# Two-layer trunk: spatial gating, biased attention, conv module, convolutional feed-forward

A Trainium2 kernel in Tile, and a series of changes to it. Each change is traced through the code, then its result is given.

The kernel runs 1024 tokens of width 1024 as two halves of 512. It computes gated and attention branches, then per half an output projection, feed-forward blocks with a three-tap token convolution, a 31-tap convolution module and layer norms. Most fp32 matmul operands are split into a high and a low part, and `mm3` sums three matmuls of the parts in PSUM; ScalarE does activations and rounding, VectorE and GpSimd the elementwise work, and the sync queue the transfers. From `fp` on, the stages are Python generators that `go` and `mix` advance step by step, so the step counts fix the order in which instructions are written in the code. Tiles live in tagged slots (`"u"`, `"d"` and `"c"` have 2, 4 and 2 PSUM slots; `wr`, `wh` and `wl` have 3 each), and dependencies between tile accesses are ordered automatically. The feed-forward of the second half takes its two missing tokens from `hal`, which the first half's `up` steps fill.

## The inputs

The reference program's inputs, by name, type and shape:

~~~text
x: float32 [1, 1024, 1024]
rel_table: float32 [32, 8]
ab_w_in: float32 [1, 1024, 2328]
ab_sgu_ln_g: float32 [1, 512]
ab_sgu_ln_b: float32 [1, 512]
ab_sgu_w: float32 [1, 8, 128, 128]
ab_sgu_b: float32 [1, 8, 128]
ab_cmp_pe_k: float32 [1, 32, 64]
ab_cmp_w1_k: float32 [1, 2048, 128]
ab_cmp_w2_k: float32 [1, 128, 64]
ab_cmp_pe_v: float32 [1, 32, 64]
ab_cmp_w1_v: float32 [1, 2048, 128]
ab_cmp_w2_v: float32 [1, 128, 64]
ab_w_out: float32 [1, 1024, 1024]
c_w_in: float32 [1, 1024, 2048]
c_b_in: float32 [1, 2048]
c_dw_w: float32 [1, 31, 1024]
c_dw_b: float32 [1, 1024]
c_norm_g: float32 [1, 1024]
c_norm_b: float32 [1, 1024]
c_w_out: float32 [1, 1024, 1024]
ffn_w_up: float32 [2, 1024, 5632]
ffn_conv_w: float32 [2, 3, 5632]
ffn_conv_b: float32 [2, 5632]
ffn_w_down: float32 [2, 2816, 1024]
ln_mix_g: float32 [2, 1024]
ln_mix_b: float32 [2, 1024]
ln_ffn_g: float32 [2, 1024]
ln_ffn_b: float32 [2, 1024]
~~~

## The kernel

This version passes the check below.

~~~python
import math
from contextlib import ExitStack
import numpy as np
import concourse.bass as bass
import concourse.tile as tile
from concourse import mybir
from concourse._compat import with_exitstack
F32 = mybir.dt.float32
F32R = mybir.dt.float32r
I32 = mybir.dt.int32
AF = mybir.ActivationFunctionType
OP = mybir.AluOpType
PSUM = bass.MemoryType.PSUM
D = 1024
T = 1024
H = 512
ALPHA = (2 * 2) ** 0.25
EPS = 1e-5
NPAIR = 22
KG = [(0, 8), (8, 16), (16, 22)]
FW = 1152
F2W = 256
VEC = {}
_n = 0
for _name, _w in (("cbin", 16), ("dww", 248), ("dwb", 8), ("cng", 8), ("cnb", 8),
                  ("fw0", 132), ("fb0", 44), ("fw1", 132), ("fb1", 44)):
    VEC[_name] = (_n, _w)
    _n += _w
NVEC = _n
@with_exitstack
def trunk_kernel(ctx, tc, xt, wab, wv, w280, wst, sgub, sgulg, sgulb, pe_k, pe_v, w1k, w1v, w2k, w2v,
                 relt, oneh, ident_in, wout, cwin, cwout, wup, wdn, wlast, vecs, flag, lns, xn, out):
    nc = tc.nc
    pool = lambda name, **k: tc.tile_pool(name=name, bufs=1, reuse_waits="tile", **k)
    const = ctx.enter_context(tc.tile_pool(name="const", bufs=1))
    wp = ctx.enter_context(tc.tile_pool(name="wp", bufs=1))
    ap = ctx.enter_context(tc.tile_pool(name="ap", bufs=1))
    es = ExitStack()
    pe_ = ExitStack()
    ps = pe_.enter_context(pool("ps", space=PSUM))
    def A(tag, dtype=F32, shape=(128, 8, 512), name="A"):
        return ap.tile(list(shape), dtype, name=name, tag=tag, bufs=2)
    def W4(dtype, shape=(128, 1024), name="w", tag="wr"):
        return wp.tile(list(shape), dtype, name=name, tag=tag, bufs={"wr": 3, "wh": 3, "wl": 3}[tag])
    def pss(name="s", shape=(128, 512)):
        return ps.tile(list(shape), F32, name=name, tag="s", bufs=4)
    def psb(name="b", shape=(128, 1024)):
        return ps.tile(list(shape), F32, name=name, tag="b", bufs=2)
    def split(hi, lo, src, leng=None):
        nc.scalar.activation(hi, src, AF.Copy)
        (leng or nc.vector).tensor_tensor(lo, src, hi.bitcast(F32), op=OP.subtract)
    def wload(src, n=1024, leng=None):
        raw = W4(F32, name="wraw")
        wh = W4(F32R, name="wh", tag="wh")
        wl = W4(F32R, name="wl", tag="wl")
        nc.sync.dma_start(raw[:, :n], src)
        nc.scalar.activation(wh[:, :n], raw[:, :n], AF.Copy)
        for c0 in range(0, n, 512):
            c = slice(c0, min(n, c0 + 512))
            (leng or nc.gpsimd).tensor_tensor(wl[:, c], raw[:, c], wh[:, c].bitcast(F32), op=OP.subtract)
        return wh, wl
    def mm3(out_, ah, al, bh, bl, first, last):
        nc.tensor.matmul(out_, ah, bl, start=first, stop=False)
        nc.tensor.matmul(out_, al, bh, start=False, stop=False)
        nc.tensor.matmul(out_, ah, bh, start=False, stop=last)
    def mtile(out_, w, xh, xl, kn=8):
        wh, wl = w
        for k in range(kn):
            s = slice(k * 128, (k + 1) * 128)
            mm3(out_, wh[:, s], wl[:, s], xh[:, k, :], xl[:, k, :], k == 0, k == kn - 1)
    XT = {}
    def load_x(h):
        xh, xl = XT[h] = A("xh", F32R, name="XTh"), A("xl", F32R, name="XTl")
        raw = xp.tile([128, 8, 512], F32, name="xraw", bufs=2)
        cuts = (0, 2, 4, 6, 8) if h else (0, 1, 2, 3, 4, 6, 8)
        for k0, k1 in zip(cuts, cuts[1:]):
            k = slice(k0, k1)
            nc.sync.dma_start(raw[:, k, :], xt[h, :, k, :])
            split(xh[:, k, :], xl[:, k, :], raw[:, k, :])
            yield
    def rev(t_, a, n):
        return t_[:, a + n - 1:(a - 1 if a else None):-1]
    def rstd_of(mv, tmp):
        nc.vector.tensor_scalar(tmp[:, 0:1], mv[:, 1:2], EPS, None, op0=OP.add)
        nc.gpsimd.tensor_tensor(tmp[:, 1:2], tmp[:, 0:1], half, op=OP.pow)
        return tmp[:, 1:2]
    half = const.tile([128, 1], F32, name="half")
    nc.gpsimd.memset(half, -0.5)
    uT = A("z", F32, (128, 4, 1024), name="uT")
    def u_tile(m, w, h):
        p = pss("pu")
        mtile(p, w, *XT[h])
        nc.scalar.activation(uT[:, m, h * H:(h + 1) * H], p, AF.Gelu_apprx_tanh)
    xs = ExitStack()
    xp = xs.enter_context(pool("xraw"))
    x0 = load_x(0)
    wu = [(W4(F32, name="wraw"), W4(F32R, name="wh", tag="wh"), W4(F32R, name="wl", tag="wl")) for _ in range(2)]
    for c0 in (0, 512):
        for m in range(2):
            raw, wh, wl = (t_[:, c0:c0 + 512] for t_ in wu[m])
            nc.sync.dma_start(raw, wab[m][:, c0:c0 + 512])
            split(wh, wl, raw, nc.gpsimd if m else None)
            next(x0)
    for h in range(2):
        for _ in x0 if h == 0 else load_x(1):
            pass
        p = [pss("pu") for _ in range(2)]
        for k in range(8):
            s = slice(k * 128, (k + 1) * 128)
            for m in range(2):
                wh, wl = wu[m][1:]
                xh, xl = (t_[:, k, :] for t_ in XT[h])
                nc.tensor.matmul(p[m], wh[:, s], xh, start=k == 0, stop=False)
                nc.tensor.matmul(p[m], wl[:, s], xh, start=False, stop=False)
                nc.tensor.matmul(p[m], wh[:, s], xl, start=False, stop=k == 7)
        for m in range(2):
            nc.scalar.activation(uT[:, m, h * H:(h + 1) * H], p[m], AF.Gelu_apprx_tanh)
    xs.close()
    ident = const.tile([128, 128], F32, name="ident")
    vec = const.tile([128, NVEC], F32, name="vec")
    V = {n: vec[:, o:o + w] for n, (o, w) in VEC.items()}
    flg = const.tile([128, 1], F32, name="flg")
    def col(n, i):
        return V[n][:, i:i + 1]
    fd = tc.dram_tile([8, FW + F2W], F32, name="fd")
    mixd = tc.dram_tile([8, 128, 1024], F32, name="mixd")
    def tables():
        nc.sync.dma_start(ident, ident_in)
        nc.sync.dma_start(vec, vecs)
        nc.sync.dma_start(flg, flag)
        with pool("tab") as tp:
            rt = tp.tile([33, 8], F32, name="rt")
            nc.sync.dma_start(rt, relt)
            oh = tp.tile([33, FW + F2W], F32, name="oh")
            nc.sync.dma_start(oh, oneh)
            for c0 in range(0, FW + F2W, 512):
                c1 = min(c0 + 512, FW + F2W)
                p = pss("ptab")
                nc.tensor.matmul(p[:8, :c1 - c0], rt, oh[:, c0:c1], start=True, stop=True)
                fs = tp.tile([8, 512], F32, name="fs", bufs=2)
                nc.vector.tensor_scalar(fs[:, :c1 - c0], p[:8, :c1 - c0], -1.0, None, op0=OP.mult)
                nc.sync.dma_start(fd[:, c0:c1], fs[:, :c1 - c0])
    with pool("gm") as gp:
        for m in range(2, 4):
            w = wload(wab[m])
            for h in range(2):
                u_tile(m, w, h)
        wvh = gp.tile([128, 8, 512], F32R, name="wvh")
        wvl = gp.tile([128, 8, 512], F32R, name="wvl")
        for c in range(4):
            raw = W4(F32, (128, 2, 512), name="wvraw")
            nc.sync.dma_start(raw, wv[c])
            split(wvh[:, 2 * c:2 * c + 2, :], wvl[:, 2 * c:2 * c + 2, :], raw, nc.gpsimd)
        wsr = W4(F32, (128, 8, 128), name="wsr")
        nc.sync.dma_start(wsr, wst)
        nc.gpsimd.affine_select(wsr, wsr, pattern=[[0, 8], [1, 128]], compare_op=OP.is_ge, fill=0.0, base=0,
                                channel_multiplier=-1)
        wsh = gp.tile([128, 8, 128], F32R, name="wsh")
        wsl = gp.tile([128, 8, 128], F32R, name="wsl")
        split(wsh, wsl, wsr)
        bT_s = gp.tile([128, 4, 128], F32, name="bTs")
        nc.sync.dma_start(bT_s, sgub)
        lg = gp.tile([128, 512], F32, name="lg")
        lb = gp.tile([128, 512], F32, name="lb")
        for t_, s_ in ((lg, sgulg), (lb, sgulb)):
            nc.sync.dma_start(t_, bass.AP(tensor=s_.tensor, offset=s_.offset, ap=[[0, 128], [1, 512]]))
        tables()
        for c in range(8):
            h, tt = divmod(c, 4)
            xh, xl = XT[h]
            ts = slice(tt * 128, (tt + 1) * 128)
            p = pss("pv")
            for k in range(8):
                mm3(p, xh[:, k, ts], xl[:, k, ts], wvh[:, k, :], wvl[:, k, :], k == 0, k == 7)
            vg = gp.tile([128, 512], F32, name="vg", bufs=2)
            nc.scalar.activation(vg, p, AF.Gelu_apprx_tanh)
            st = gp.tile([128, 6], F32, name="vst", bufs=2)
            mv = gp.tile([128, 2], F32, name="vmv", bufs=2)
            tm = gp.tile([128, 2], F32, name="vtm", bufs=2)
            nc.vector.bn_stats(st, vg)
            nc.vector.bn_aggr(mv, st)
            r = rstd_of(mv, tm)
            nc.vector.tensor_scalar(vg, vg, mv[:, 0:1], r, op0=OP.subtract, op1=OP.mult)
            nc.gpsimd.tensor_tensor(vg, vg, lg, op=OP.mult)
            nc.gpsimd.tensor_tensor(vg, vg, lb, op=OP.add)
            vh = gp.tile([128, 512], F32R, name="vh", bufs=2)
            vl = gp.tile([128, 512], F32R, name="vl", bufs=2)
            split(vh, vl, vg)
            pg = psb("pg", (128, 4, 256))
            for pr in range(4):
                s = slice(pr * 128, (pr + 1) * 128)
                mm3(pg[:, pr, :], vh[:, s], vl[:, s], wsh[:, 2 * pr:2 * pr + 2, :], wsl[:, 2 * pr:2 * pr + 2, :],
                    True, True)
            cs = slice(c * 128, (c + 1) * 128)
            at = gp.tile([128, 4, 128], F32, name="at", bufs=1)
            for hf in range(2):
                r_ = slice(hf * 64, hf * 64 + 64)
                nc.vector.tensor_tensor(at[r_], pg[r_, :, hf * 128:(hf + 1) * 128], bT_s[r_], op=OP.add)
            nc.vector.tensor_tensor(at, at, uT[:, :, cs], op=OP.mult)
            nc.sync.dma_start(mixd[:4, :, cs].rearrange("m p t -> p m t"), at)
    kp = es.enter_context(pool("kv"))
    vcc = kp.tile([128, 2, 128], F32R, name="vcc")
    nc.gpsimd.memset(vcc.bitcast(F32)[64:], 0.0)
    gates = kp.tile([128, 8, 24], F32, name="gates")
    KS = {}
    for n in "sw":
        KS[n] = kp.tile([128, 2, 2, 1088 if n == "s" else 1024], F32R, name="K" + n)
    KX = KS["s"]
    KC, KS["s"] = KX[:, :, :, :64], KX[:, :, :, 64:]
    with pool("cmp") as cp:
        K2 = {}
        for m, pe in ((4, pe_k), (5, pe_v)):
            k2 = K2[m] = cp.tile([128, 2, 2, 1074], F32R, name=f"k2{m}")
            nc.gpsimd.memset(k2[:, :, :, 1057:].bitcast(F32), 0.0)
            w = wload(wab[m])
            per = cp.tile([128, 32], F32, name="per")
            nc.sync.dma_start(per, pe)
            for g in range(2):
                split(k2[:, 0, g, 1025:1057], k2[:, 1, g, 1025:1057], per)
            for h in range(2):
                p = pss("pk")
                mtile(p, w, *XT[h])
                c0 = h * H
                a, b = slice(0, 64), slice(64, 128)
                split(k2[a, 0, 0, c0 + 1:c0 + 513], k2[a, 1, 0, c0 + 1:c0 + 513], p[a])
                split(k2[b, 0, 1, c0:c0 + 512], k2[b, 1, 1, c0:c0 + 512], p[b])
                kf = k2.bitcast(F32)
                lo = max(c0, 1)
                nc.sync.dma_start(kf[b, :, 0, lo:c0 + 512], kf[a, :, 0, lo + 1:c0 + 513])
                if h == 1:
                    nc.sync.dma_start(kf[b, :, 0, H:H + 1], kf[a, :, 0, H + 1:H + 2])
                nc.sync.dma_start(kf[a, :, 1, c0 + 1:c0 + 513], kf[b, :, 1, c0:c0 + 512])
        def keys(i, n):
            w = wload(wab[6 + i])
            K = KS[n]
            for h in range(2):
                p = pss("pk")
                mtile(p, w, *XT[h])
                cs = slice(h * H, (h + 1) * H)
                for g in range(2):
                    a = slice(g * 64, g * 64 + 64)
                    b = slice(64 - g * 64, 128 - g * 64)
                    split(K[a, g, 0, cs], K[a, g, 1, cs], p[a])
                    nc.sync.dma_start(K.bitcast(F32)[b, g, :, cs], K.bitcast(F32)[a, g, :, cs])
        w2t = A("z", F32R, (128, 2, 2, 128), name="w2")
        W2 = {}
        for m, w2 in ((4, w2k), (5, w2v)):
            W2[m] = w2h, w2l = w2t[:, m - 4, 0], w2t[:, m - 4, 1]
            raw = W4(F32, (128, 128), name="w2r")
            nc.sync.dma_start(raw, w2)
            split(w2h, w2l, raw)
        keys(0, "s")
        HID = {}
        for m, w1 in ((4, w1k), (5, w1v)):
            k2 = K2[m]
            p = pss("ph")
            for half_ in range(2):
                wh, wl = wload(w1[half_])
                for i in range(8):
                    rp = half_ * 8 + i
                    s = slice(i * 128, (i + 1) * 128)
                    e = 1 + 2 * rp
                    rh = k2[:, 0, :, e:e + 1041:16]
                    rl = k2[:, 1, :, e:e + 1041:16]
                    mm3(p[:, :132], wh[:, s], wl[:, s], rh, rl, rp == 0, rp == 15)
            bias = cp.tile([128, 1], F32, name="cb", bufs=2)
            nc.vector.tensor_copy(bias, p[:, 64:65])
            hid = cp.tile([128, 2, 64], F32, name="hid")
            nc.scalar.activation(hid, p[:, :132].rearrange("p (g c) -> p g c", c=66)[:, :, :64], AF.Gelu_apprx_tanh,
                                 bias=bias)
            hh = cp.tile([128, 2, 64], F32R, name=f"hh{m}")
            hl = cp.tile([128, 2, 64], F32R, name=f"hl{m}")
            split(hh, hl, hid)
            HID[m] = hh, hl
        keys(1, "w")
        for m, w2 in ((4, w2k), (5, w2v)):
            hh, hl = HID[m]
            w2h, w2l = W2[m]
            p = pss("pc")
            if m == 4:
                mm3(p[:, :128], w2h, w2l, hh, hl, True, True)
                pv_ = p[:, :128].rearrange("p (g c) -> p g c", c=64)
                split(KC[:, :, 0, :], KC[:, :, 1, :], pv_)
            else:
                for g in range(2):
                    mm3(p[:64, g * 64:(g + 1) * 64], hh[:, g, :], hl[:, g, :], w2h[:, :64], w2l[:, :64], True, True)
                    split(vcc[:64, g, :64], vcc[:64, g, 64:], p[:64, g * 64:(g + 1) * 64])
    kp = es.enter_context(pool("kv2"))
    VT = kp.tile([128, 8, 2, 2, 128], F32R, name="VT")
    with pool("qk") as qp:
        wsth = qp.tile([128, 8, 280], F32R, name="w280h")
        wstl = qp.tile([128, 8, 280], F32R, name="w280l")
        QS = {}
        for h in range(2):
            QS[h] = A("xh" if h else "z", F32R, name="QS")
            for m in range(4):
                w = wload(wab[8 + m])
                p = pss("pq")
                mtile(p, w, *XT[h])
                ql = qp.tile([128, 512], F32R, name="ql")
                for e in range(2):
                    a = slice(e * 64, e * 64 + 64)
                    q_ = QS[h][a, 2 * m + e, :]
                    nc.scalar.activation(q_, p[a], AF.Copy, scale=-0.125)
                    nc.vector.scalar_tensor_tensor(ql[a], p[a], -0.125, q_.bitcast(F32), op0=OP.mult, op1=OP.subtract)
                for e in range(2):
                    a = slice(e * 64, e * 64 + 64)
                    b = slice(64 - e * 64, 128 - e * 64)
                    nc.sync.dma_start(QS[h].bitcast(F32)[b, 2 * m + e, :], ql.bitcast(F32)[a])
                if h == 0:
                    c = slice(2 * m, 2 * m + 2)
                    raw = W4(F32, (128, 2, 280), name="wraw")
                    nc.sync.dma_start(raw, w280[m])
                    split(wsth[:, c, :], wstl[:, c, :], raw, nc.gpsimd)
            xh, xl = XT[h]
            for tt in range(4):
                c = 4 * h + tt
                ts = slice(tt * 128, (tt + 1) * 128)
                p = pss("pv")
                for k in range(8):
                    mm3(p[:, :280], xh[:, k, ts], xl[:, k, ts], wsth[:, k, :], wstl[:, k, :], k == 0, k == 7)
                pv_ = p[:, :256].rearrange("p (s g d) -> p s g d", s=2, g=2)
                split(VT[:, c, :, :, :64], VT[:, c, :, :, 64:], pv_)
                nc.scalar.activation(gates[:, c, :], p[:, 256:280], AF.Tanh, scale=0.5)
                nc.vector.tensor_scalar(gates[:, c, :], gates[:, c, :], 1.0, 0.5, op0=OP.add, op1=OP.mult)
    Z = {}
    ST = {}
    def product(lhs, src, kn, done, banks=None):
        for dh in range(2):
            p = banks() if banks and dh == 0 else [psn("d", "pd") for _ in range(4)]
            for b in range((kn + 1) // 2):
                nb = min(2, kn - 2 * b)
                wh, wl = wload(src(dh, b)[:, :nb * 512], nb * 512)
                for tt in range(4):
                    ts = slice(tt * 128, (tt + 1) * 128)
                    for i in range(nb):
                        k = 2 * b + i
                        h_, l_ = lhs(k)
                        s = slice(i * 512, (i + 1) * 512)
                        mm3(p[tt], h_[:, ts], l_[:, ts], wh[:, s], wl[:, s], k == 0, k == kn - 1)
                    if 2 * b + 2 >= kn:
                        done(tt, dh, p[tt])
                yield
    def into(h, first, last):
        z = Z[h]
        if last:
            st = ST[h] = (fp if h else const).tile([128, 4, 2, 6], F32, name="st")
        def f(tt, dh, p):
            zs = z[:, tt, dh * 512:(dh + 1) * 512]
            if first:
                nc.vector.scalar_tensor_tensor(zs, zs, ALPHA, p, op0=OP.mult, op1=OP.add)
            else:
                nc.vector.tensor_tensor(zs, zs, p, op=OP.add)
            if last:
                nc.vector.bn_stats(st[:, tt, dh, :], zs)
        return f
    def mixed(h, m_):
        for k in range(8):
            if h:
                raw = tmp("mraw")
                nc.sync.dma_start(raw, mixd[k, :, H:])
            elif k % 2 == 0:
                raws = W4(F32, (128, 2, 512), name="mraw")
                nc.sync.dma_start(raws, mixd[k:k + 2, :, :H].rearrange("m p t -> p m t"))
            split(*m_[k], raw if h else raws[:, k % 2], None if h else nc.gpsimd)
            if k % 2:
                yield
    def out_proj(h, m_, banks=None):
        Z[h] = A("z", F32, (128, 4, 1024), name="Z")
        for tt in range(4):
            nc.sync.dma_start(Z[h][:, tt, :], xn[h, :, tt, :])
        return product(lambda k: m_[k], lambda dh, b: wout[dh * 4 + b], 8, into(h, True, True), banks)
    def go_banks():
        b = [psb("pd", (128, 2, 512)) for _ in range(2)]
        return [b[i // 2][:, i % 2] for i in range(4)]
    def late(qi):
        if qi == 0:
            mh, ml = A("xh", F32R, name="MTh"), A("xl", F32R, name="MTl")
            m0.extend((mh[:, k, :], ml[:, k, :]) for k in range(8))
            LATE.append(mixed(0, m0))
            next(LATE[0])
            next(LATE[0])
        elif qi == 1:
            for _ in LATE[0]:
                pass
        else:
            if len(LATE) == 1:
                LATE.append(out_proj(0, m0, go_banks))
            next(LATE[1])
    m0 = []
    LATE = []
    pe_.close()
    ps = es.enter_context(pool("ps1", space=PSUM))
    with pool("att") as tp:
        units = [(h, m, qi) for h in range(2) for m in range(4) for qi in range(4)]
        TB = {}
        PT = {}
        def tables_of(h, m):
            nb = 512 * (h + 1)
            B = []
            bcm = tp.tile([128, 2, 120], F32, name="bcm", bufs=2)
            nc.gpsimd.memset(bcm[:, :, :57], 1e30)
            for e in range(2):
                hd = 2 * m + e
                b_ = W4(F32, (128, 1152), name="B")
                nc.sync.dma_start(b_[:, 128:128 + nb], bass.AP(tensor=fd.tensor, offset=fd.offset + hd * (FW + F2W),
                                                               ap=[[1, 128], [1, nb]]))
                B.append(b_)
                nc.gpsimd.tensor_copy(bcm[:, e, 57:88], b_[:, 128:609:16])
                if h == 1:
                    nc.gpsimd.tensor_copy(bcm[:, e, 88:120], b_[:, 624:1121:16])
                    nc.sync.dma_start(b_[:, :128], bass.AP(tensor=fd.tensor, offset=fd.offset + hd * (FW + F2W) + FW,
                                                           ap=[[1, 128], [1, 128]]))
            return B, bcm
        def front(u):
            h, m, qi = units[u]
            g = m // 2
            if qi == 0:
                TB[h, m] = tables_of(h, m)
            B, bcm = TB[h, m]
            qb = 4 * h + qi
            n = 128 * (qb + 1)
            nn = min(n, 512)
            k0 = n - nn
            far = qb >= 4
            nw = 640 if far else nn
            slot = (("xh", "xl", "", "z", "xl"), ("xh", "xl", "", "z", "xl", "z"))[h]
            slot = slot[u % len(slot)] if u < 30 else ("", "z")[u - 30]
            if slot:
                P = A(slot, F32, (128, 2, 1792), name="P")
            else:
                P = tp.tile([128, 2, 1792], F32, name="P")
            nc.gpsimd.memset(P[:, :, 1728:], 0.0)
            mx = tp.tile([128, 2, 3], F32, name="mx", bufs=4)
            sm = tp.tile([128, 2, 3], F32, name="sm", bufs=4)
            for e in range(2):
                hd = 2 * m + e
                q_ = QS[h][:, hd, qi * 128:(qi + 1) * 128]
                def ttr(dst, src, tab, mi, init=1e30):
                    nc.vector.tensor_tensor_reduce(dst, src, tab, 1.0, init, op0=OP.add, op1=OP.min,
                                                   accum_out=mx[:, e, mi:mi + 1])
                def logits(o, K, a, b):
                    nc.tensor.matmul(o, q_, K[:, 0, a:b], start=True, stop=False)
                    nc.tensor.matmul(o, q_, K[:, 1, a:b], start=False, stop=True)
                def ex(i, o, ln_, mi):
                    nc.scalar.activation(P[:, e, o:o + ln_], P[:, e, o:o + ln_], AF.Exp, bias=mx[:, e, mi:mi + 1],
                                         scale=-1.0, accum_out=sm[:, e, i:i + 1])
                Ls = psb("Ls")
                s0, n1 = (0, 512) if qb == 7 else (64, n) if qb < 3 else (544 - n // 2, n // 2 - 32)
                if qb == 7:
                    logits(Ls[:, :512], KS["s"][:, g], 0, 512)
                else:
                    logits(Ls[:, s0 - 64:s0 + n1], KX[:, g], 0, 64 + n1)
                if n > n1:
                    logits(Ls[:, s0 + n1:s0 + n], KS["s"][:, g], n1, n)
                ttr(P[:, e, :n], Ls[:, s0:s0 + n], rev(B[e], 128, n), 1)
                ex(1, 0, n, 1)
                Lw = psb("Lw")
                logits(Lw[:, :nn], KS["w"][:, g], k0, k0 + nn)
                if far:
                    logits(Lw[:, 512:640], KS["w"][:, g], k0 - 128, k0)
                Lc = Ls[:, s0 - 64:s0]
                if qb == 7:
                    Lc = Lw[:, 640:704]
                    logits(Lc, KC[:, g], 0, 64)
                ttr(P[:, e, 1024:1024 + nw], Lw[:, :nw], rev(B[e], 128 + nn - nw, nw), 2)
                ttr(P[:, e, 1664:1728], Lc, rev(bcm[:, e, :], 8 * qb, 64), 0)
                ex(2, 1024, nw, 2)
                ex(0, 1664, 64, 0)
            nc.vector.tensor_scalar(sm, sm, 1e-30, None, op0=OP.max)
            nc.vector.reciprocal(sm, sm)
            nc.vector.tensor_tensor(sm, sm, gates[:, qb, 6 * m:6 * m + 6].rearrange("p (e b) -> p e b", e=2),
                                    op=OP.mult)
            if qb == 0:
                nc.vector.tensor_scalar(sm[:, :, 0:1], sm[:, :, 0:1], flg, None, op0=OP.mult)
            for i, o, ln_ in ((1, 0, n), (2, 1024, nw), (0, 1664, 64)):
                for e in range(2):
                    nc.gpsimd.tensor_scalar(P[:, e, o:o + ln_], P[:, e, o:o + ln_], sm[:, e, i:i + 1], 0.0,
                                            op0=OP.mult, op1=OP.add)
            PT[u] = P
        def back(u):
            h, m, qi = units[u]
            g = m // 2
            qb = 4 * h + qi
            k0 = max(0, 128 * (qb + 1) - 512)
            nn = 128 * (qb + 1) - k0
            P = PT.pop(u)
            tiles = [(kt * 128, 128, VT[:, kt, 0, g, :]) for kt in range(qb + 1)]
            tiles += [(1024 + i * 128, 128, VT[:, k0 // 128 + i, 1, g, :]) for i in range(nn // 128)]
            if qb >= 4:
                tiles.append((1536, 128, VT[:, k0 // 128 - 1, 1, g, :]))
            tiles.append((1664, 128, vcc[:, g, :]))
            O = ps.tile([128, 256], F32, name="O", bufs=1)
            for i0 in range(0, len(tiles), 2):
                grp = tiles[i0:i0 + 2]
                pt = ps.tile([128, 2, 256], F32, name="pt", bufs=3)
                for j, (o, kn, _) in enumerate(grp):
                    for e in range(2):
                        nc.tensor.transpose(pt[:, j, e * 128:(e + 1) * 128], P[:, e, o:o + kn], ident)
                pth = W4(F32R, (128, 2, 256), name="pth", tag="wh")
                ptl = W4(F32R, (128, 2, 256), name="ptl", tag="wl")
                ng = len(grp)
                split(pth[:, :ng], ptl[:, :ng], pt[:, :ng])
                for j, (o, kn, v_) in enumerate(grp):
                    f, l = i0 + j == 0, i0 + j == len(tiles) - 1
                    nc.tensor.matmul(O, v_, pth[:, j], start=f, stop=False)
                    nc.tensor.matmul(O, v_, ptl[:, j], start=False, stop=l)
                if u >= 30 and i0 == 6:
                    late(2)
            osb = tp.tile([128, 256], F32, name="osb", bufs=2)
            nc.scalar.activation(osb, O, AF.Copy)
            osw = tp.tile([128, 128], F32, name="osw", bufs=2)
            nc.sync.dma_start(osw[0:64], osb[64:128, 0:128])
            nc.sync.dma_start(osw[64:128], osb[0:64, 128:256])
            qs_ = slice(qb * 128, (qb + 1) * 128)
            nc.gpsimd.tensor_tensor(osw[0:64], osb[0:64, 0:128], osw[0:64], op=OP.add)
            nc.gpsimd.tensor_tensor(osw[64:128], osb[64:128, 128:256], osw[64:128], op=OP.add)
            nc.sync.dma_start(mixd[4 + m, :, qs_], osw)
        ahead = 0
        for u in range(32):
            front(u)
            if u >= 30:
                continue
            if u >= ahead:
                back(u - ahead)
            if u == 28:
                late(0)
        for u in range(30 - ahead, 30):
            back(u)
        late(1)
        for u in range(30, 32):
            back(u)
    es.close()
    fp = ctx.enter_context(pool("ffn"))
    ps = ctx.enter_context(pool("ps2", space=PSUM))
    def tmp(name, w=512, bufs=4):
        return fp.tile([128, w], F32, name=name, tag="t", bufs=bufs)
    def psn(tag, name, shape=(128, 512)):
        return ps.tile(list(shape), F32, name=name, tag=tag, bufs={"u": 2, "d": 4, "c": 2}[tag])
    def rsqrt(v, n):
        t_ = fp.tile([128, 3, n], F32, name="nw", bufs=2)
        y, e, x_ = t_[:, 0, :], t_[:, 1, :], t_[:, 2, :]
        nc.vector.tensor_scalar(x_, v, EPS, None, op0=OP.add)
        nc.vector.tensor_scalar(y.bitcast(I32), x_.bitcast(I32), -0.5, 1597463007.0, op0=OP.mult, op1=OP.add)
        for _ in range(3):
            nc.vector.tensor_tensor(e, y, y, op=OP.mult)
            nc.vector.scalar_tensor_tensor(e, e, -0.5, x_, op0=OP.mult, op1=OP.mult)
            nc.vector.scalar_tensor_tensor(y, e, 1.5, y, op0=OP.add, op1=OP.mult)
        return y
    def affine(i):
        g = [fp.tile([128, 1024], F32, name="gb", tag="nrm", bufs=2) for _ in range(2)]
        for k in range(2):
            s_ = lns[2 * i + k]
            nc.sync.dma_start(g[k], bass.AP(tensor=s_.tensor, offset=s_.offset, ap=[[0, 128], [1, 1024]]))
        return g
    def normed(h, tt, gb, pieces=1, pw=False):
        mv = fp.tile([128, 2], F32, name="mv", bufs=2)
        nc.vector.bn_aggr(mv, ST[h][:, tt])
        r = rstd_of(mv, fp.tile([128, 2], F32, name="tm", bufs=2)) if pw else rsqrt(mv[:, 1:2], 1)
        w = D // pieces
        for i in range(pieces):
            c = slice(i * w, i * w + w)
            zt = Z[h][:, tt, c]
            nc.vector.scalar_tensor_tensor(zt, zt, mv[:, 0:1], gb[0][:, c], op0=OP.subtract, op1=OP.mult)
            nc.vector.scalar_tensor_tensor(zt, zt, r, gb[1][:, c], op0=OP.mult, op1=OP.add)
            yield zt
    def norm(h, gb):
        xh, xl = XT[h] = A("xh", F32R, name="XTh"), A("xl", F32R, name="XTl")
        for tt in range(4):
            ts = slice(tt * 128, (tt + 1) * 128)
            (n_,) = normed(h, tt, gb)
            for k0 in (0, 4):
                p = psn("c", "pn", (128, 4, 128))
                for k in range(4):
                    nc.tensor.transpose(p[:, k, :], n_[:, (k0 + k) * 128:(k0 + k + 1) * 128], ident)
                split(xh[:, k0:k0 + 4, ts], xl[:, k0:k0 + 4, ts], p)
            yield
    bg = []
    def pump(k):
        for _ in range(min(k, len(bg))):
            bg.pop(0)()
    def go(gen, n=10 ** 6, rate=0):
        for _ in range(n):
            if next(gen, 1):
                break
            pump(rate)
    hal = fp.tile([128, 44, 2], F32, name="halo")
    cor = fp.tile([128, 44, 2], F32, name="cor")
    def ffn(h, l, tail=None):
        xh, xl = XT[h]
        z = Z[h]
        cw = V[f"fw{l}"].rearrange("p (m k) -> p m k", k=3)
        cb = f"fb{l}"
        if h == 1:
            cor2 = tmp("cor2")[:, :44]
            nc.vector.tensor_tensor(cor[:, :, 0], hal[:, :, 1], cw[:, :, 1], op=OP.mult)
            nc.vector.tensor_tensor(cor2, hal[:, :, 0], cw[:, :, 0], op=OP.mult)
            nc.vector.tensor_tensor(cor[:, :, 0], cor[:, :, 0], cor2, op=OP.add)
            nc.vector.tensor_tensor(cor[:, :, 1], hal[:, :, 1], cw[:, :, 0], op=OP.mult)
        prod = {}
        def up(j):
            acc = []
            for e in range(2):
                mt = 2 * j + e
                w = wload(wup[l, mt])
                p = psn("u", "pu")
                mtile(p, w, xh, xl)
                a = tmp("acc")
                nc.scalar.activation(a, p, AF.Identity, scale=cw[:, mt, 2:3], bias=col(cb, mt))
                nc.vector.scalar_tensor_tensor(a[:, 1:], p[:, :511], cw[:, mt, 1:2], a[:, 1:], op0=OP.mult, op1=OP.add)
                nc.vector.scalar_tensor_tensor(a[:, 2:], p[:, :510], cw[:, mt, 0:1], a[:, 2:], op0=OP.mult, op1=OP.add)
                if h == 0:
                    nc.vector.tensor_copy(hal[:, mt, :], p[:, 510:512])
                else:
                    nc.vector.tensor_tensor(a[:, 0:2], a[:, 0:2], cor[:, mt, :], op=OP.add)
                acc.append(a)
                if e == 0:
                    nc.scalar.activation(a, a, AF.Gelu_apprx_tanh)
                    yield
            nc.gpsimd.tensor_tensor(acc[0], acc[0], acc[1], op=OP.mult)
            hi = fp.tile([128, 512], F32R, name="ph", tag="p", bufs=18)
            lo = fp.tile([128, 512], F32R, name="pl", tag="p", bufs=18)
            split(hi, lo, acc[0], nc.gpsimd)
            prod[j] = (hi, lo)
            yield
        def down_last(tail):
            rh, rl = A("xh", F32R, (128, 4, 1024), name="RH"), A("xl", F32R, (128, 4, 1024), name="RL")
            rz = A("z", F32R, (128, 4, 1024), name="RZ")
            parts = [(rh[:, i], rl[:, i]) if i < 4 else (rz[:, i - 4], rz[:, i - 2]) for i in range(6)]
            for i, (wh, wl) in enumerate(parts):
                raw = W4(F32, name="wraw")
                nc.sync.dma_start(raw[:, :1024], wlast[i])
                split(wh, wl, raw[:, :1024], nc.gpsimd)
                yield
            done = into(h, False, True)
            for tt in range(4):
                ts = slice(tt * 128, (tt + 1) * 128)
                for dh in range(2):
                    s = slice(dh * 512, (dh + 1) * 512)
                    p = psn("d", "pd")
                    for k, (wh, wl) in enumerate(parts):
                        ah, al = prod[16 + k]
                        mm3(p, ah[:, ts], al[:, ts], wh[:, s], wl[:, s], k == 0, k == 5)
                    done(tt, dh, p)
                tail(tt)
                yield
        def down(gi):
            j0, j1 = KG[gi]
            return product(lambda k: prod[j0 + k], lambda dh, b: wdn[l, gi * 8 + dh * 4 + b], j1 - j0,
                           into(h, gi == 0, gi == 2))
        done = 0
        for gi, (j0, j1) in enumerate(KG):
            top = min(j1 + 1, NPAIR)
            if tail and gi == 2:
                last = down_last(tail)
            while done < top:
                for _ in up(done):
                    yield
                    if tail and gi == 2 and done < 20:
                        next(last)
                done += 1
            yield from last if tail and gi == 2 else down(gi)
    tails = fp.tile([128, 8, 30], F32, name="tails")
    for n_ in ("cbin", "cng", "cnb"):
        nc.vector.tensor_scalar(V[n_], V[n_], 0.5, None, op0=OP.mult)
    hb, hng, hnb = V["cbin"], V["cng"], V["cnb"]
    CV = {}
    def conv_in(h):
        xh, xl = XT[h]
        dww = V["dww"].rearrange("p (m k) -> p m k", k=31)
        CV[h] = []
        def taps(ht, j):
            c = []
            def first():
                c.append(psn("c", "cacc"))
                nc.scalar.activation(c[0], ht[:, 30:], AF.Identity, scale=dww[:, j, 30:31], bias=col("dwb", j))
            def tap(k):
                def f():
                    nc.vector.scalar_tensor_tensor(c[0] if k else ht[:, :H], ht[:, k:k + H], dww[:, j, k:k + 1],
                                                   c[0], op0=OP.mult, op1=OP.add)
                return f
            return [first] + [tap(k) for k in range(29, -1, -1)]
        for j in range(8):
            ht = fp.tile([128, 30 + H], F32, name="ht", bufs=8)
            p = psn("u", "pca")
            mtile(p, wload(cwin[2 * j]), xh, xl)
            nc.scalar.activation(ht[:, 30:], p, AF.Identity, scale=0.5, bias=hb[:, 2 * j:2 * j + 1])
            yield
            p = psn("u", "pcg")
            mtile(p, wload(cwin[2 * j + 1]), xh, xl)
            th = tmp("th")
            nc.scalar.activation(th, p, AF.Tanh, scale=0.5, bias=hb[:, 2 * j + 1:2 * j + 2])
            nc.vector.scalar_tensor_tensor(ht[:, 30:], th, 1.0, ht[:, 30:], op0=OP.add, op1=OP.mult)
            if h == 0:
                nc.gpsimd.memset(ht[:, :30], 0.0)
                nc.gpsimd.tensor_copy(tails[:, j, :], ht[:, H:])
            else:
                nc.gpsimd.tensor_copy(ht[:, :30], tails[:, j, :])
            CV[h].append(ht)
            bg.extend(taps(ht, j))
            yield
    SC = {}
    def conv_norm(h):
        cv = CV[h]
        sh, sl = SC[h] = A("xh", F32R, name="Sh"), A("xl", F32R, name="Sl")
        for tt in range(4):
            ts = slice(tt * 128, (tt + 1) * 128)
            st = fp.tile([128, 2, 6], F32, name="cst")
            pz = []
            for i in range(2):
                p = psn("d", "pz")
                pz.append(p)
                for k in range(4):
                    nc.tensor.transpose(p[:, k * 128:(k + 1) * 128], cv[4 * i + k][:, ts], ident)
                nc.vector.bn_stats(st[:, i, :], p)
            mv = fp.tile([128, 2], F32, name="mv", bufs=2)
            nc.vector.bn_aggr(mv, st)
            r = rsqrt(mv[:, 1:2], 1)
            n_ = fp.tile([128, 1024], F32, name="nrm", tag="nrm", bufs=2)
            for i in range(2):
                nc.vector.tensor_scalar(n_[:, i * 512:(i + 1) * 512], pz[i], mv[:, 0:1], r, op0=OP.subtract, op1=OP.mult)
            for k0 in (0, 4):
                p = psn("c", "pn", (128, 4, 128))
                for k in range(4):
                    nc.tensor.transpose(p[:, k, :], n_[:, (k0 + k) * 128:(k0 + k + 1) * 128], ident)
                th = n_[:, k0 * 128:k0 * 128 + 512].rearrange("p (k t) -> p k t", k=4)
                for i in range(4):
                    k = k0 + i
                    nc.scalar.activation(p[:, i, :], p[:, i, :], AF.Identity, scale=hng[:, k:k + 1], bias=hnb[:, k:k + 1])
                nc.scalar.activation(th, p, AF.Tanh)
                nc.vector.scalar_tensor_tensor(th, th, 1.0, p, op0=OP.add, op1=OP.mult)
                split(sh[:, k0:k0 + 4, ts], sl[:, k0:k0 + 4, ts], th, nc.gpsimd)
            yield
    def conv_out(h):
        sh, sl = SC[h]
        return product(lambda k: (sh[:, k, :], sl[:, k, :]), lambda dh, b: cwout[dh * 4 + b], 8, into(h, True, True))
    def final(h, gb):
        def f(tt):
            n = 2 if h else 1
            for i, n_ in enumerate(normed(h, tt, gb, n, h == 1)):
                w = D // n
                nc.sync.dma_start(out[h * H + tt * 128:h * H + (tt + 1) * 128, i * w:i * w + w], n_)
        return f
    def mix(gen, other, k):
        for i, _ in enumerate(gen):
            go(other, k if isinstance(k, int) else k[i])
    O0 = LATE[1]
    m1 = [[fp.tile([128, 512], F32R, name="mt", tag="p", bufs=18) for _ in range(2)] for k in range(8)]
    for _ in mixed(1, m1):
        go(O0, 1)
    g0 = affine(0)
    go(O0)
    O1 = out_proj(1, m1)
    mix(norm(0, g0), O1, 2)
    go(O1)
    F00 = ffn(0, 0)
    mix(norm(1, g0), F00, 1)
    go(F00, 56)
    F10 = ffn(1, 0)
    go(F10, 2)
    g1 = affine(1)
    go(F00)
    mix(norm(0, g1), F10, 1)
    go(F10, 4)
    go(conv_in(0), rate=4)
    go(F10, 40, rate=5)
    pump(10 ** 6)
    mix(conv_norm(0), F10, [3, 3, 2, 2])
    g2 = affine(2)
    go(conv_out(0))
    mix(norm(0, g2), F10, 1)
    F01 = ffn(0, 1)
    go(F01, 2)
    g1 = affine(1)
    go(F10)
    mix(norm(1, g1), F01, 1)
    go(F01, 4)
    go(conv_in(1), rate=4)
    go(F01, 40, rate=5)
    pump(10 ** 6)
    mix(conv_norm(1), F01, [3, 3, 2, 2])
    g2 = affine(2)
    go(conv_out(1))
    mix(norm(1, g2), F01, 1)
    g3 = affine(3)
    F11 = ffn(1, 1, final(1, g3))
    go(F01)
    for tt in range(4):
        final(0, g3)(tt)
        go(F11, 2)
    go(F11)
def _bucket_rows():
    dist = np.arange(1024)
    me = 16
    nf = np.maximum(dist, me).astype(np.float32)
    large = me + (np.log(nf / np.float32(me)) / np.float32(math.log(2048 / me)) * np.float32(32 - me)).astype(np.int32)
    bucket = np.where(dist < me, dist, np.minimum(large, 31))
    f = np.zeros((33, FW + F2W), np.float32)
    for i in range(FW):
        d_ = i - 127
        f[bucket[d_] if 0 <= d_ < 1024 else 32, i] = 1.0
    for i in range(F2W):
        d_ = 385 + i
        f[bucket[d_] if d_ < 512 else 32, FW + i] = 1.0
    return f
def _layout(inputs):
    g = {k: np.asarray(v) for k, v in inputs.items()}
    c = np.ascontiguousarray
    def mt(w):
        k, n = w.shape
        return c(w.reshape(k // 128, 128, n // 128, 128).transpose(2, 1, 0, 3).reshape(n // 128, 128, k))
    def nt(w):
        k, n = w.shape
        if k % 256:
            w, k = np.concatenate([w, np.zeros((128, n), w.dtype)]), k + 128
        return c(w.reshape(k // 256, 2, 128, n // 512, 512).transpose(3, 0, 2, 1, 4).reshape(-1, 128, 1024))
    def pv(a):
        return a.reshape(-1, 128).T
    a = {}
    x = g["x"][0]
    a["xt"] = c(x.T.reshape(8, 128, 2, 512).transpose(2, 1, 0, 3))
    w = g["ab_w_in"][0]
    cols = np.concatenate([np.arange(0, 512), np.arange(1536, 1664), np.arange(1664, 1792), np.arange(1792, 1920),
                           np.arange(2048, 2176), np.arange(1024, 1536)])
    a["wab"] = mt(w[:, cols])
    a["wv"] = c(w[:, 512:1024].reshape(4, 2, 128, 512).transpose(0, 2, 1, 3))
    n280 = np.concatenate([np.arange(1920, 2048), np.arange(2176, 2304), np.arange(2304, 2328)])
    a["w280"] = c(w[:, n280].reshape(4, 2, 128, 280).transpose(0, 2, 1, 3))
    a["wst"] = c(g["ab_sgu_w"][0].transpose(2, 0, 1))
    sb = g["ab_sgu_b"][0].reshape(4, 2, 1, 128)
    a["sgub"] = c(np.broadcast_to(sb, (4, 2, 64, 128)).transpose(1, 2, 0, 3).reshape(128, 4, 128))
    a["sgulg"] = c(g["ab_sgu_ln_g"][0])
    a["sgulb"] = c(g["ab_sgu_ln_b"][0])
    for n in "kv":
        pe = g[f"ab_cmp_pe_{n}"][0].T
        a[f"pe_{n}"] = c(np.concatenate([pe, np.concatenate([pe[:, 1:], pe[:, 31:]], 1)], 0))
        a[f"w1{n}"] = c(g[f"ab_cmp_w1_{n}"][0].reshape(2, 8, 128, 128).transpose(0, 2, 1, 3).reshape(2, 128, 1024))
        w2 = g[f"ab_cmp_w2_{n}"][0]
        a[f"w2{n}"] = c(np.concatenate([w2, w2], 1))
    rt = g["rel_table"]
    a["relt"] = c(np.concatenate([rt, np.full((1, 8), -1e30, rt.dtype)], 0))
    a["oneh"] = _bucket_rows()
    a["ident_in"] = np.eye(128, dtype=np.float32)
    a["wout"] = nt(g["ab_w_out"][0])
    ci = g["c_w_in"][0]
    inter = np.arange(2048).reshape(2, 8, 128).transpose(1, 0, 2).reshape(-1)
    a["cwin"] = mt(ci[:, inter])
    a["cwout"] = nt(g["c_w_out"][0])
    fi = np.arange(5632).reshape(2, 22, 128).transpose(1, 0, 2).reshape(-1)
    a["wup"] = np.stack([mt(g["ffn_w_up"][l][:, fi]) for l in range(2)])
    dn = np.zeros((2, 24, 128, 1024), np.float32)
    for l in range(2):
        for gi, (j0, j1) in enumerate(KG):
            w = nt(g["ffn_w_down"][l][j0 * 128:j1 * 128])
            n = len(w) // 2
            for dh in range(2):
                dn[l, gi * 8 + dh * 4:gi * 8 + dh * 4 + n] = w[dh * n:dh * n + n]
    a["wdn"] = dn
    a["wlast"] = c(g["ffn_w_down"][1][KG[2][0] * 128:].reshape(6, 128, 1024))
    vec = {"cbin": pv(g["c_b_in"][0][inter]), "dwb": pv(g["c_dw_b"][0]),
           "dww": g["c_dw_w"][0].reshape(31, 8, 128).transpose(2, 1, 0).reshape(128, 248),
           "cng": pv(g["c_norm_g"][0]), "cnb": pv(g["c_norm_b"][0])}
    for l in range(2):
        vec[f"fw{l}"] = g["ffn_conv_w"][l][:, fi].reshape(3, 44, 128).transpose(2, 1, 0).reshape(128, 132)
        vec[f"fb{l}"] = pv(g["ffn_conv_b"][l][fi])
    a["vecs"] = c(np.concatenate([vec[n] for n in VEC], 1))
    a["flag"] = (np.arange(128) >= 31).astype(np.float32).reshape(128, 1)
    a["lns"] = np.stack([g[f"ln_{n}_{p}"][l] for l in range(2) for n in ("mix", "ffn") for p in "gb"])
    a["xn"] = c(x.reshape(2, 4, 128, 1024).transpose(0, 2, 1, 3))
    return a
def kernel(**inputs):
    import concourse.bacc as _bacc
    from concourse.bass_utils import run_bass_kernel_spmd as _run
    nc = _bacc.Bacc("TRN2", target_bir_lowering=False, num_devices=1)
    arrays = _layout(inputs)
    args = {n: nc.dram_tensor(n, a.shape, mybir.dt.from_np(a.dtype), kind="ExternalInput").ap() for n, a in arrays.items()}
    out = nc.dram_tensor("out_0_dram", (T, D), F32, kind="ExternalOutput").ap()
    with tile.TileContext(nc, schedule_with_timeline_sim=True) as tc:
        trunk_kernel(tc, **args, out=out)
    r = _run(nc, [arrays], core_ids=[0])
    return r.results[0]["out_0_dram"].reshape(1, T, D)
~~~

## The check

Each version is built for the chip and then run in the instruction-level simulator with its race detector on. The run must end, and the outputs must be finite and agree with the reference within bounds. A version can fail by a data race (a PSUM bank conflict among them), a semaphore race, a deadlock, NaN or inf, wrong values, a read of memory that it has not written, or a refusal by the build. The simulator fills memory that was never written with NaN and refuses most reads of bytes that still belong to an earlier tile. Tile gives a tile its slot at its first write; tiles of one tag take their slots in the order in which the code first writes them, while other ready work may be reordered; a deadlock over slots is found when the kernel is built.

## Change 1, to the kernel above

~~~diff
--- before.py
+++ after.py
@@ -537,26 +537,16 @@
         return fp.tile([128, w], F32, name=name, tag="t", bufs=bufs)
     def psn(tag, name, shape=(128, 512)):
         return ps.tile(list(shape), F32, name=name, tag=tag, bufs={"u": 2, "d": 4, "c": 2}[tag])
-    def rsqrt(v, n):
-        t_ = fp.tile([128, 3, n], F32, name="nw", bufs=2)
-        y, e, x_ = t_[:, 0, :], t_[:, 1, :], t_[:, 2, :]
-        nc.vector.tensor_scalar(x_, v, EPS, None, op0=OP.add)
-        nc.vector.tensor_scalar(y.bitcast(I32), x_.bitcast(I32), -0.5, 1597463007.0, op0=OP.mult, op1=OP.add)
-        for _ in range(3):
-            nc.vector.tensor_tensor(e, y, y, op=OP.mult)
-            nc.vector.scalar_tensor_tensor(e, e, -0.5, x_, op0=OP.mult, op1=OP.mult)
-            nc.vector.scalar_tensor_tensor(y, e, 1.5, y, op0=OP.add, op1=OP.mult)
-        return y
     def affine(i):
         g = [fp.tile([128, 1024], F32, name="gb", tag="nrm", bufs=2) for _ in range(2)]
         for k in range(2):
             s_ = lns[2 * i + k]
             nc.sync.dma_start(g[k], bass.AP(tensor=s_.tensor, offset=s_.offset, ap=[[0, 128], [1, 1024]]))
         return g
-    def normed(h, tt, gb, pieces=1, pw=False):
+    def normed(h, tt, gb, pieces=1):
         mv = fp.tile([128, 2], F32, name="mv", bufs=2)
         nc.vector.bn_aggr(mv, ST[h][:, tt])
-        r = rstd_of(mv, fp.tile([128, 2], F32, name="tm", bufs=2)) if pw else rsqrt(mv[:, 1:2], 1)
+        r = rstd_of(mv, fp.tile([128, 3], F32, name="tm", bufs=2))
         w = D // pieces
         for i in range(pieces):
             c = slice(i * w, i * w + w)
@@ -597,6 +587,8 @@
             nc.vector.tensor_tensor(cor2, hal[:, :, 0], cw[:, :, 0], op=OP.mult)
             nc.vector.tensor_tensor(cor[:, :, 0], cor[:, :, 0], cor2, op=OP.add)
             nc.vector.tensor_tensor(cor[:, :, 1], hal[:, :, 1], cw[:, :, 0], op=OP.mult)
+            for i in range(2):
+                nc.vector.tensor_tensor(cor[:, :, i], cor[:, :, i], V[cb], op=OP.add)
         prod = {}
         def up(j):
             acc = []
@@ -606,13 +598,14 @@
                 p = psn("u", "pu")
                 mtile(p, w, xh, xl)
                 a = tmp("acc")
-                nc.scalar.activation(a, p, AF.Identity, scale=cw[:, mt, 2:3], bias=col(cb, mt))
+                nc.scalar.activation(a[:, 2 * h:], p[:, 2 * h:], AF.Identity, scale=cw[:, mt, 2:3], bias=col(cb, mt))
+                for i in range(2 * h):
+                    nc.scalar.activation(a[:, i:i + 1], p[:, i:i + 1], AF.Identity, scale=cw[:, mt, 2:3],
+                                         bias=cor[:, mt, i:i + 1])
                 nc.vector.scalar_tensor_tensor(a[:, 1:], p[:, :511], cw[:, mt, 1:2], a[:, 1:], op0=OP.mult, op1=OP.add)
                 nc.vector.scalar_tensor_tensor(a[:, 2:], p[:, :510], cw[:, mt, 0:1], a[:, 2:], op0=OP.mult, op1=OP.add)
                 if h == 0:
                     nc.vector.tensor_copy(hal[:, mt, :], p[:, 510:512])
-                else:
-                    nc.vector.tensor_tensor(a[:, 0:2], a[:, 0:2], cor[:, mt, :], op=OP.add)
                 acc.append(a)
                 if e == 0:
                     nc.scalar.activation(a, a, AF.Gelu_apprx_tanh)
@@ -715,10 +708,12 @@
                 nc.vector.bn_stats(st[:, i, :], p)
             mv = fp.tile([128, 2], F32, name="mv", bufs=2)
             nc.vector.bn_aggr(mv, st)
-            r = rsqrt(mv[:, 1:2], 1)
+            tm = fp.tile([128, 3], F32, name="tm", bufs=2)
+            r = rstd_of(mv, tm)
+            nc.vector.scalar_tensor_tensor(tm[:, 2:3], mv[:, 0:1], -1.0, r, op0=OP.mult, op1=OP.mult)
             n_ = fp.tile([128, 1024], F32, name="nrm", tag="nrm", bufs=2)
             for i in range(2):
-                nc.vector.tensor_scalar(n_[:, i * 512:(i + 1) * 512], pz[i], mv[:, 0:1], r, op0=OP.subtract, op1=OP.mult)
+                nc.scalar.activation(n_[:, i * 512:(i + 1) * 512], pz[i], AF.Identity, scale=r, bias=tm[:, 2:3])
             for k0 in (0, 4):
                 p = psn("c", "pn", (128, 4, 128))
                 for k in range(4):
@@ -737,7 +732,7 @@
     def final(h, gb):
         def f(tt):
             n = 2 if h else 1
-            for i, n_ in enumerate(normed(h, tt, gb, n, h == 1)):
+            for i, n_ in enumerate(normed(h, tt, gb, n)):
                 w = D // n
                 nc.sync.dma_start(out[h * H + tt * 128:h * H + (tt + 1) * 128, i * w:i * w + w], n_)
         return f
~~~

The change replaces `rsqrt` with `rstd_of`, moves the normalisation of `pz` in `conv_norm` to scalar activations, and folds `cor` into the bias of the first two columns in `ffn`. Two things are to be checked: whether columns 0 and 1 of `a` receive the convolution bias and `cor` exactly once for `h == 1`, and whether `tm` holds the rstd and negated mean product until both activations read them.

`cor[:, :, 0]` holds two halo products and `cor[:, :, 1]` one; the new loop adds the 44 columns of `V[cb]` to each. `F00` has taken 4 + 56 = 60 steps when `F10` starts, which covers all 44 `up` steps that fill `hal`; `go(F01)` ends before `F11` steps. In `up`, `a[:, 2:]` takes `col(cb, mt)`, columns 0 and 1 take `cor[:, mt, i:i + 1]`, and the later add is deleted. The vector instructions then add only taps inside the half. Bias and halo therefore enter each column once. For `h == 0` the range is empty and the first activation spans 512 columns.

`rstd_of` writes `tm[:, 0:1]` and `tm[:, 1:2]`, and `tm[:, 2:3]` becomes minus mean times `r`. The Trainium skill, page "ScalarE: Activation LUTs", gives ACTIVATE as func(scale * in + bias), so each half of `n_` is (`pz` - mean) * `r`. Tag `tm` has 2 slots, every tile is `[128, 3]`, and a slot passes on only after its last reader, so both activations find their operands intact.

Verdict: it passes the check.

Result: the version passed the check.

## Change 2, on top of change 1

~~~diff
--- before.py
+++ after.py
@@ -84,8 +84,9 @@
         nc.vector.tensor_scalar(tmp[:, 0:1], mv[:, 1:2], EPS, None, op0=OP.add)
         nc.gpsimd.tensor_tensor(tmp[:, 1:2], tmp[:, 0:1], half, op=OP.pow)
         return tmp[:, 1:2]
-    half = const.tile([128, 1], F32, name="half")
-    nc.gpsimd.memset(half, -0.5)
+    half4 = const.tile([128, 4], F32, name="half4")
+    nc.gpsimd.memset(half4, -0.5)
+    half = half4[:, 0:1]
     uT = A("z", F32, (128, 4, 1024), name="uT")
     def u_tile(m, w, h):
         p = pss("pu")
@@ -537,6 +538,11 @@
         return fp.tile([128, w], F32, name=name, tag="t", bufs=bufs)
     def psn(tag, name, shape=(128, 512)):
         return ps.tile(list(shape), F32, name=name, tag=tag, bufs={"u": 2, "d": 4, "c": 2}[tag])
+    def rstd4(mv):
+        t_ = fp.tile([128, 2, 4], F32, name="r4")
+        nc.vector.tensor_scalar(t_[:, 0], mv[:, :, 1], EPS, None, op0=OP.add)
+        nc.gpsimd.tensor_tensor(t_[:, 1], t_[:, 0], half4, op=OP.pow)
+        return t_[:, 1]
     def affine(i):
         g = [fp.tile([128, 1024], F32, name="gb", tag="nrm", bufs=2) for _ in range(2)]
         for k in range(2):
@@ -556,9 +562,16 @@
             yield zt
     def norm(h, gb):
         xh, xl = XT[h] = A("xh", F32R, name="XTh"), A("xl", F32R, name="XTl")
+        mv = fp.tile([128, 4, 2], F32, name="mv4")
+        for tt in range(4):
+            nc.vector.bn_aggr(mv[:, tt], ST[h][:, tt])
+        r = rstd4(mv)
+        yield
         for tt in range(4):
             ts = slice(tt * 128, (tt + 1) * 128)
-            (n_,) = normed(h, tt, gb)
+            n_ = Z[h][:, tt]
+            nc.vector.scalar_tensor_tensor(n_, n_, mv[:, tt, 0:1], gb[0], op0=OP.subtract, op1=OP.mult)
+            nc.vector.scalar_tensor_tensor(n_, n_, r[:, tt:tt + 1], gb[1], op0=OP.mult, op1=OP.add)
             for k0 in (0, 4):
                 p = psn("c", "pn", (128, 4, 128))
                 for k in range(4):
@@ -746,7 +759,7 @@
     g0 = affine(0)
     go(O0)
     O1 = out_proj(1, m1)
-    mix(norm(0, g0), O1, 2)
+    mix(norm(0, g0), O1, [1, 2, 2, 2, 1])
     go(O1)
     F00 = ffn(0, 0)
     mix(norm(1, g0), F00, 1)
~~~

The change computes all four rstd values of `norm` at once through `rstd4`, adds a leading `yield`, and gives the first `mix` a step list. Two things are to be checked: whether all four rows of `ST[h]` are complete when `norm` takes its first step, and whether `F10` and `F01` hold no open accumulator of tag `"d"` when the `conv_out` calls begin.

Every `norm` call follows an exhausted producer: `go(O0)`, `go(O1)`, `go(F00)`, `go(conv_out(0))`, `go(F10)` or `go(conv_out(1))`. Each runs `bn_stats` for all four rows, so `ST[h]` is complete before the four `bn_aggr`.

`norm` now yields 5 times, and `mix(norm(0, g1), F10, 1)` steps `F10` at each yield. Before `conv_out(0)`, `F10` takes 2 + 5 + 4 + 40 + 10 = 61 steps. Sixty are 18 up, 8 down, 16 up, 8 down and 10 up. Step 61 is the first of three blocks in the first half of `down(2)`; it opens four `"d"` tiles, all 4 slots, which `done` frees in step 63.

`go(conv_out(0))` writes its 8 blocks next. Its first matmul waits for a `"d"` slot, three blocks hold the 3 `wh` slots for their matmuls, and the fourth block's `wh` waits. Steps 62 and 63 come later in the code, so their `wh` queue behind it. `"d"` needs step 63, step 63 needs `wh`, and `wh` needs `"d"`. `F01` also reaches 61 before `conv_out(1)`, but that call comes later.

Verdict: it deadlocks.

Result: the version deadlocked.

~~~text
DeadlockException: Deadlock detected!
Tile pd_12414 (needed by I-12425, InstMatmult from kernel.py::63) is waiting for a slot of tag 'd' of pool 'ps2' (bufs=4); all of that tag's slots are held by pd_12374, pd_12375, pd_12376, pd_12377.
Tile wh_12512 (needed by I-12515, InstActivation from kernel.py::57) is waiting for a slot of tag 'wh' (without tag= or offset=, a tile's tag is its name) of pool 'wp' (bufs=3); all of that tag's slots are held by wh_12419, wh_12450, wh_12481.
Tile gb_13015 (needed by I-13017, InstDMACopy from kernel.py::550) is waiting for a slot of tag 'nrm' of pool 'ffn' (bufs=2); all of that tag's slots are held by gb_12409, gb_12410.
[cut]
~~~

## Change 3, on top of change 1

~~~diff
--- before.py
+++ after.py
@@ -84,8 +84,9 @@
         nc.vector.tensor_scalar(tmp[:, 0:1], mv[:, 1:2], EPS, None, op0=OP.add)
         nc.gpsimd.tensor_tensor(tmp[:, 1:2], tmp[:, 0:1], half, op=OP.pow)
         return tmp[:, 1:2]
-    half = const.tile([128, 1], F32, name="half")
-    nc.gpsimd.memset(half, -0.5)
+    half4 = const.tile([128, 4], F32, name="half4")
+    nc.gpsimd.memset(half4, -0.5)
+    half = half4[:, 0:1]
     uT = A("z", F32, (128, 4, 1024), name="uT")
     def u_tile(m, w, h):
         p = pss("pu")
@@ -537,6 +538,11 @@
         return fp.tile([128, w], F32, name=name, tag="t", bufs=bufs)
     def psn(tag, name, shape=(128, 512)):
         return ps.tile(list(shape), F32, name=name, tag=tag, bufs={"u": 2, "d": 4, "c": 2}[tag])
+    def rstd4(mv):
+        t_ = fp.tile([128, 2, 4], F32, name="r4")
+        nc.vector.tensor_scalar(t_[:, 0], mv[:, :, 1], EPS, None, op0=OP.add)
+        nc.gpsimd.tensor_tensor(t_[:, 1], t_[:, 0], half4, op=OP.pow)
+        return t_[:, 1]
     def affine(i):
         g = [fp.tile([128, 1024], F32, name="gb", tag="nrm", bufs=2) for _ in range(2)]
         for k in range(2):
@@ -556,9 +562,16 @@
             yield zt
     def norm(h, gb):
         xh, xl = XT[h] = A("xh", F32R, name="XTh"), A("xl", F32R, name="XTl")
+        mv = fp.tile([128, 4, 2], F32, name="mv4")
+        for tt in range(4):
+            nc.vector.bn_aggr(mv[:, tt], ST[h][:, tt])
+        r = rstd4(mv)
+        yield
         for tt in range(4):
             ts = slice(tt * 128, (tt + 1) * 128)
-            (n_,) = normed(h, tt, gb)
+            n_ = Z[h][:, tt]
+            nc.vector.scalar_tensor_tensor(n_, n_, mv[:, tt, 0:1], gb[0], op0=OP.subtract, op1=OP.mult)
+            nc.vector.scalar_tensor_tensor(n_, n_, r[:, tt:tt + 1], gb[1], op0=OP.mult, op1=OP.add)
             for k0 in (0, 4):
                 p = psn("c", "pn", (128, 4, 128))
                 for k in range(4):
@@ -746,16 +759,16 @@
     g0 = affine(0)
     go(O0)
     O1 = out_proj(1, m1)
-    mix(norm(0, g0), O1, 2)
+    mix(norm(0, g0), O1, [2, 2, 2, 2, 0])
     go(O1)
     F00 = ffn(0, 0)
-    mix(norm(1, g0), F00, 1)
+    mix(norm(1, g0), F00, [1, 1, 1, 1, 0])
     go(F00, 56)
     F10 = ffn(1, 0)
     go(F10, 2)
     g1 = affine(1)
     go(F00)
-    mix(norm(0, g1), F10, 1)
+    mix(norm(0, g1), F10, [1, 1, 1, 1, 0])
     go(F10, 4)
     go(conv_in(0), rate=4)
     go(F10, 40, rate=5)
@@ -776,7 +789,7 @@
     mix(conv_norm(1), F01, [3, 3, 2, 2])
     g2 = affine(2)
     go(conv_out(1))
-    mix(norm(1, g2), F01, 1)
+    mix(norm(1, g2), F01, [1, 1, 1, 1, 0])
     g3 = affine(3)
     F11 = ffn(1, 1, final(1, g3))
     go(F01)
~~~

The change computes the four rstd values of `norm` together through `rstd4`, adds a leading `yield`, and gives four of the `mix` calls five-entry step lists. Two things are to be checked: whether `F10` and `F01` each stand at a step with no open `"d"` tile when `conv_out` starts, and whether the single-buffered `mv4` and `r4` tiles keep their values until the last row of each `norm` reads them.

Before `conv_out(0)`, `F10` takes 2 + 4 + 4 + 40 + 10 = 60 steps, ending on its last `up` with no `"d"` tile open. `mix(norm(1, g1), F01, 1)` has no step list, and `norm` now yields 5 times. Before `conv_out(1)`, `F01` therefore takes 2 + 5 + 4 + 40 + 10 = 61 steps. Step 61 is the first of three blocks in the first half of `down(2)`. It writes four `"d"` tiles, which fill all 4 slots until `done` reads them in step 63.

`go(conv_out(1))` then writes 8 blocks. The first matmul needs a `"d"` slot. The `wh` tiles of three blocks fill the 3 slots of that tag and stay until their matmuls run; the fourth `wh` waits behind them. `F01`'s steps 62 and 63 write their `wh` later in the code, so they follow it. Step 63 waits for `wh`, `wh` for `"d"`, and `"d"` for step 63.

`mv4` and `r4` keep their values: the next `norm` is written after the previous one is exhausted, and its tiles wait for the last reader.

Verdict: it deadlocks.

Result: the version deadlocked.

~~~text
DeadlockException: Deadlock detected!
Tile pd_16352 (needed by I-16363, InstMatmult from kernel.py::63) is waiting for a slot of tag 'd' of pool 'ps2' (bufs=4); all of that tag's slots are held by pd_16312, pd_16313, pd_16314, pd_16315.
Tile wh_16450 (needed by I-16453, InstActivation from kernel.py::57) is waiting for a slot of tag 'wh' (without tag= or offset=, a tile's tag is its name) of pool 'wp' (bufs=3); all of that tag's slots are held by wh_16357, wh_16388, wh_16419.
Tile gb_16834 (needed by I-16836, InstDMACopy from kernel.py::550) is waiting for a slot of tag 'nrm' of pool 'ffn' (bufs=2); all of that tag's slots are held by gb_16347, gb_16348.
[cut]
~~~

## Change 4, on top of change 1

~~~diff
--- before.py
+++ after.py
@@ -84,8 +84,9 @@
         nc.vector.tensor_scalar(tmp[:, 0:1], mv[:, 1:2], EPS, None, op0=OP.add)
         nc.gpsimd.tensor_tensor(tmp[:, 1:2], tmp[:, 0:1], half, op=OP.pow)
         return tmp[:, 1:2]
-    half = const.tile([128, 1], F32, name="half")
-    nc.gpsimd.memset(half, -0.5)
+    half4 = const.tile([128, 4], F32, name="half4")
+    nc.gpsimd.memset(half4, -0.5)
+    half = half4[:, 0:1]
     uT = A("z", F32, (128, 4, 1024), name="uT")
     def u_tile(m, w, h):
         p = pss("pu")
@@ -467,10 +468,9 @@
                 ttr(P[:, e, 1664:1728], Lc, rev(bcm[:, e, :], 8 * qb, 64), 0)
                 ex(2, 1024, nw, 2)
                 ex(0, 1664, 64, 0)
-            nc.vector.tensor_scalar(sm, sm, 1e-30, None, op0=OP.max)
             nc.vector.reciprocal(sm, sm)
-            nc.vector.tensor_tensor(sm, sm, gates[:, qb, 6 * m:6 * m + 6].rearrange("p (e b) -> p e b", e=2),
-                                    op=OP.mult)
+            nc.vector.scalar_tensor_tensor(sm, sm, 1e30, gates[:, qb, 6 * m:6 * m + 6].rearrange("p (e b) -> p e b", e=2),
+                                           op0=OP.min, op1=OP.mult)
             if qb == 0:
                 nc.vector.tensor_scalar(sm[:, :, 0:1], sm[:, :, 0:1], flg, None, op0=OP.mult)
             for i, o, ln_ in ((1, 0, n), (2, 1024, nw), (0, 1664, 64)):
~~~

The change widens the exponent tile to `half4` with `half` as a view of it, and in `front` replaces the clamp of `sm` before the reciprocal by a minimum fused with the gate multiply. Two things are to be checked: whether every sum in `sm` gives a finite, correct weight with the clamp after the reciprocal, and whether `half` still supplies `rstd_of` with one initialised exponent per partition.

`ttr` stores negated logits plus table in `P` and their minimum, started from 1e30, in `mx`. `ex` evaluates `AF.Exp` with `scale=-1.0` and `bias=mx`. The Trainium skill, page "ScalarE activation tables: per-element evaluation and per-set limits", states that the argument is one fp32 fused multiply-add, so at the minimum it is exactly 0 and contributes one. A compressed row without a visible block holds 1e30 from the `bcm` memset and from the masked entries of `fd`, where a small logit is absorbed; its minimum is 1e30 and its sum is again at least one. All six entries of `sm` are thus at least about one, the reciprocals are at most about one, and neither `1e-30` before nor `1e30` after alters them. The fused instruction leaves reciprocal times gate, and `flg` still zeroes the first rows.

`half4` is `[128, 4]`, and one memset fills all of it with -0.5. `half4[:, 0:1]` is one column on 128 partitions, the shape of `tmp[:, 0:1]` in `rstd_of`. The memset stands before every call, and the overlap orders the reads after it.

Verdict: it passes the check.

Result: the version passed the check.

## Change 5, on top of change 4

~~~diff
--- before.py
+++ after.py
@@ -84,9 +84,8 @@
         nc.vector.tensor_scalar(tmp[:, 0:1], mv[:, 1:2], EPS, None, op0=OP.add)
         nc.gpsimd.tensor_tensor(tmp[:, 1:2], tmp[:, 0:1], half, op=OP.pow)
         return tmp[:, 1:2]
-    half4 = const.tile([128, 4], F32, name="half4")
-    nc.gpsimd.memset(half4, -0.5)
-    half = half4[:, 0:1]
+    half = const.tile([128, 1], F32, name="half")
+    nc.gpsimd.memset(half, -0.5)
     uT = A("z", F32, (128, 4, 1024), name="uT")
     def u_tile(m, w, h):
         p = pss("pu")
@@ -606,6 +605,8 @@
                 nc.vector.scalar_tensor_tensor(a[:, 2:], p[:, :510], cw[:, mt, 0:1], a[:, 2:], op0=OP.mult, op1=OP.add)
                 if h == 0:
                     nc.vector.tensor_copy(hal[:, mt, :], p[:, 510:512])
+                else:
+                    nc.vector.tensor_tensor(a[:, 0:2], a[:, 0:2], cor[:, mt, :], op=OP.add)
                 acc.append(a)
                 if e == 0:
                     nc.scalar.activation(a, a, AF.Gelu_apprx_tanh)
~~~

The change replaces `half4` by a one-column tile `half`, and adds `cor` to the first two columns of `a` in `up` when `h` is 1. Two things are to be checked: whether no remaining code needs `half4` or more than one exponent column, and whether the halo terms and bias held in `cor` reach columns 0 and 1 of `a` exactly once.

`half` is read in one place, the `pow` in `rstd_of`, whose output `tmp[:, 1:2]` and input `tmp[:, 0:1]` are single columns. The three deleted lines were the only mentions of `half4`. The one-column tile, filled by the memset, serves all callers.

In the version it starts from, the opening of `ffn` for `h == 1` puts the halo products into `cor` and then adds `V[cb]` to both of its columns. In `up`, columns 0 and 1 of `a` are written by activations with `bias=cor[:, mt, i:i + 1]`, so bias and halo are already complete there. After the two tap instructions, the new `else:` branch adds `cor[:, mt, :]` to `a[:, 0:2]` again. Column 0 then carries both halo products and the bias twice; column 1 carries one halo product and the bias twice.

Columns 0 and 1 of the second half are tokens 512 and 513. The surplus goes through the gelu, the pair product and the down projection into the first rows of `Z[1]`, for all 44 channel tiles in both layers, so output rows 512 and 513 are wrong.

Verdict: it gives wrong values.

Result: the version gave wrong values.

~~~text
output 0 (1, 1024, 1024): relative error 2.212e-02 (under 2e-2 is asked for); farthest at (0, 512, 442): -0.437776654958725 for -2.025413751602173
~~~
